# A change to a kernel

A Trainium2 kernel in Tile. Each change is traced through the code before it is run; then its result is given, and at the end why.

## The inputs

From the reference program:

~~~python
D_MODEL = 1024
BATCH = 1
SEQ = 1024
DEPTH = 1
CHUNK = 64
Q_BLOCK = 128
EPS = 1e-6
DA_HEADS = 4
DA_HEAD_DIM = 64
DA_V_DIM = 2 * DA_HEAD_DIM
DA_WIDTH = DA_HEADS * DA_V_DIM
ALIBI_MAX = 8.0
RET_HEADS = 4
RET_QK_DIM = 64
RET_V_DIM = 128
RET_WIDTH = RET_HEADS * RET_V_DIM
MIX_WIDTH = DA_WIDTH + RET_WIDTH
DA_Q_COLS = DA_HEADS * 2 * DA_HEAD_DIM
DA_K_COLS = DA_HEADS * 2 * DA_HEAD_DIM
DA_V_COLS = DA_WIDTH
RET_Q_COLS = RET_HEADS * RET_QK_DIM
RET_K_COLS = RET_HEADS * RET_QK_DIM
RET_V_COLS = RET_WIDTH
RET_G_COLS = RET_WIDTH
IN_COLS = DA_Q_COLS + DA_K_COLS + DA_V_COLS + RET_Q_COLS + RET_K_COLS + RET_V_COLS + RET_G_COLS
MOE_GROUPS = 4
MOE_EXPERTS_PER_GROUP = 8
MOE_EXPERTS = MOE_GROUPS * MOE_EXPERTS_PER_GROUP
MOE_TOP_K = 2
MOE_HIDDEN = 512
MOE_BLOCK = 128
N_MIXERS = 4
D_FF = 4 * D_MODEL
RMS_EPS = 1e-6
CONV_KERNEL = 31
SHORT_CONV = 3
FOX_HEADS = 16
FOX_HEAD_DIM = D_MODEL // FOX_HEADS
GLA_HEADS = 4
GLA_DK = D_MODEL // 2
GLA_DV = D_MODEL
def setup_inputs(seed=0):
    out = dict(first_inputs(seed))
    for name, value in second_inputs(seed + 1).items():
        if name != "x":
            out[name + "_2"] = value
    return out
def setup_inputs(seed=0):
    import zlib
    import numpy as np
    out = dict(_drawn_inputs(seed))
    spreads = {}
    factors = {'da_lambda_q2': 8.0,
     'router_group_b': 4.538,
     'router_expert_b': 3.091,
     'a_b_in_2': 4.532,
     'a_ln_b_2': 5.151,
     'a_b_out_2': 3.086}
    for name, (base, spread) in spreads.items():
        noise = np.random.default_rng([zlib.crc32(name.encode()), seed]).standard_normal(out[name].shape)
        drawn = base * np.exp(spread * noise) if base else spread * noise
        out[name] = __import__('jax').numpy.asarray(drawn.astype(out[name].dtype))
    for name, factor in factors.items():
        out[name] = (out[name] * factor).astype(out[name].dtype)
    return out
~~~

## The kernel

This version passes the check below. Parts that the changes do not touch are left out, as marked.

~~~python
import math
from contextlib import ExitStack
import concourse.bass as bass
import concourse.tile as tile
from concourse import mybir
F32 = mybir.dt.float32
F32R = mybir.dt.float32r
BF16 = mybir.dt.bfloat16
I32 = mybir.dt.int32
AF = mybir.ActivationFunctionType
ALU = mybir.AluOpType
AX = mybir.AxisListType
PSUM = bass.MemoryType.PSUM
DRAM = bass.MemoryType.DRAM
S = 1024
D = 1024
KT = D // 128
EPS = 1e-6
SLOPES = [2.0 ** (-8.0 * (h + 1) / 4) for h in range(4)]
LOG_GAMMA = [math.log1p(-(2.0 ** (-5.0 - h))) for h in range(4)]
RC = 256
def f32(ap):
    return ap.bitcast(F32)
class Ctx:
    pass
def mm3(nc, out, ah, al, bh, bl, first, last):
    nc.tensor.matmul(out, lhsT=ah, rhs=bh, start=first, stop=False)
    nc.tensor.matmul(out, lhsT=ah, rhs=bl, start=False, stop=False)
    nc.tensor.matmul(out, lhsT=al, rhs=bh, start=False, stop=last)
def split(nc, hi, lo, src):
    return nc.scalar.activation(hi, src, AF.Copy), nc.vector.tensor_tensor(lo, src, f32(hi), op=ALU.subtract)
# ... lines 32 to 54 left out
WP = 4
CM = 1.6
# ... lines 57 to 59 left out
def rstd_col(nc, c, out, m, t):
    V = nc.vector
    V.tensor_scalar(t.bitcast(I32), m.bitcast(I32), 1, None, op0=ALU.logical_shift_right)
    V.tensor_scalar(out.bitcast(I32), t.bitcast(I32), -1, 0x5F3759DF, op0=ALU.mult, op1=ALU.add)
    for _ in range(3):
        V.tensor_tensor(t, out, out, op=ALU.mult)
        V.scalar_tensor_tensor(t, t, -0.5, m, op0=ALU.mult, op1=ALU.mult)
        V.scalar_tensor_tensor(out, t, 1.5, out, op0=ALU.add, op1=ALU.mult)
def pipe(gens, late=0):
    live, todo = [], list(gens)
    while live or todo:
        if todo:
            live.insert(late * len(live), todo.pop(0))
        for t in list(live):
            if next(t, 0) == 0:
                live.remove(t)
        yield
def order(tc, ins, after, sync=False):
    kind = mybir.DependencyClass.Sync if sync else mybir.DependencyClass.NoSync
    tc.add_manual_dep(ins.ins, after.ins.name, mybir.DependencyInfo(kind, mybir.DependencyReason.DATA), reason="order")
def pooler(tc, ctx):
    return lambda n, b, **k: ctx.enter_context(tc.tile_pool(name=n, bufs=b, reuse_waits="tile", **k))
def columns(c, tc, dst, rows, ps, tag):
    nc = tc.nc
    n = rows.shape[0]
    pt = ps.tile([128, 512], F32, tag=tag, name="pcol")
    nc.tensor.transpose(pt[:, 0:n], rows, c.ident[:n, :n])
    nc.vector.tensor_copy(dst, pt[:, 0:n])
def phase1a(c, tc, a, mixT):
    nc = tc.nc
    A, V = nc.scalar, nc.vector
    with ExitStack() as ctx:
# ... lines 92 to 102 left out
        c.ones_mean = cst2.tile([128, 128], F32, name="ones_mean")
        V.memset(c.ones_mean, 1.0 / 128)
        c.eps2 = cst2.tile([128, 1], F32, name="eps2")
        V.memset(c.eps2, 2.0 * EPS)
        A.preload_act_table_set("natural_log_exp_and_others")
        def big(name, dt=F32R):
            return t4.tile([128, S], dt, tag="t4", name=name)
        gcol = cst.tile([128, KT], F32, name="gcol")
        grow = cst.tile([KT, 128], F32, name="grow")
        nc.sync.dma_start(out=grow, in_=a["attn_norm_g"].rearrange("o (k p) -> (o k) p", p=128))
        xhl = [c.xw.tile([128, 2, S], F32R, tag="xw", name="xhl") for _ in range(KT)]
        loaded = []
        def load_x():
            for i in range(len(loaded), len(loaded) + 4):
                x = big("x", F32)
                nc.sync.dma_start(out=x, in_=a["x"][0, i * 128:(i + 1) * 128, :])
                loaded.append(x)
# ... lines 120 to 125 left out
        W = {}
        def load_w(n):
            if n >= len(units) or n in W:
                return
            ct = units[n]
            st = stg.tile([128, KT, 128], F32, name="wst")
            nc.sync.dma_start(out=st, in_=a["w_in"][0][:, ct * 128:(ct + 1) * 128].rearrange("(k p) c -> p k c", p=128))
            wh = whl.tile([128, KT, 128], F32R, name="wh")
            wl = whl.tile([128, KT, 128], F32R, name="wl")
            split(nc, wh, wl, st)
            W[n] = wh, wl
# ... lines 137 to 140 left out
        def normed(half):
            xs = loaded[4 * half:4 * half + 4]
            for x in xs:
                sq = sp.tile([128, D], F32, tag="cs1", name="sq")
                ms = sm.tile([128, 1], F32, name="ms")
                rs = sm.tile([128, 2], F32, name="rs")
# ... lines 147 to 150 left out
            for k in range(KT):
                pt = ps.tile([128, 512], F32, tag="mm", name="pt")
# ... lines 153 to 159 left out
        sg = cst.tile([128, 1], F32, name="sg")
        nc.sync.dma_start(out=sg, in_=a["da_subln_g"].rearrange("o p -> p o"))
        lams = sp.tile([128, 4, 64], F32, tag="cs0", bufs=4, name="lams")
# ... lines 163 to 166 left out
        bias = cst.tile([128, 1024], F32, name="dist")
        nc.sync.dma_start(out=bias, in_=a["consts"][:, 128:1152])
        V.tensor_scalar(sg, sg, -0.8 * math.sqrt(2.0), None, op0=ALU.mult)
        lam = cst.tile([128, 4], F32, name="lam")
# ... lines 171 to 178 left out
        def load_out(n):
            while len(outs) < n:
                k = len(outs)
                st = stg.tile([128, KT, 128], F32, name="wst")
                nc.sync.dma_start(out=st.rearrange("p k c -> p (k c)"), in_=a["w_out"][0][k * 128:k * 128 + 128, :])
                outs.append(st)
        soon = []
        def flush():
            while soon:
                soon.pop(0)()
        def proj(first, evacs):
# ... lines 190 to 197 left out
            for at, (u, half) in enumerate(halves_):
# ... lines 199 to 203 left out
                p = ps.tile([128, 512], F32, tag="mm", name="pp")
# ... lines 205 to 213 left out
        def head_norms(parts, gain, tables=None):
            pm = ps_s.tile([128, 2, 512], F32, tag="S", name="pm")
            for z, (o, _, _) in enumerate(parts):
                sq = sp.tile([128, 512], F32, tag="cs0", bufs=4, name="osq")
                A.activation(sq, o, AF.Square)
                nc.tensor.matmul(pm[:, z], lhsT=c.ones_mean, rhs=sq, start=True, stop=True)
            r = sp.tile([128, 2, 512], F32, tag="cs1", name="ors")
            t = sp.tile([128, 2, 512], F32, tag="cs0", bufs=4, name="ort")
# ... lines 222 to 231 left out
        HALF = [slice(0, 512), slice(512, 1024)]
        def natural(vt, half, dst):
            pt = ps.tile([128, 4, 128], F32, tag="mm", name="pv")
            for j in range(4):
                nc.tensor.transpose(pt[:, j], vt[:, half * 512 + j * 128:half * 512 + (j + 1) * 128], c.ident)
            split(nc, dst[0], dst[1], pt)
        class DA:
            def __init__(s, h):
                s.h = h
            def evacs(s):
                s.Q0, s.Q1, s.K0, s.K1, s.L0, s.L1 = (big(n) for n in ("Q0", "Q1", "K0", "K1", "L0", "L1"))
                s.vh = t4.tile([128, 8, 128], F32R, tag="t4", name="vh")
                s.vl = t4.tile([128, 8, 128], F32R, tag="t4", name="vl")
                s.vt = big("vT", F32)
                sc = 0.125 / SLOPES[s.h]
                def evq(p, half):
                    o = slice(half * 512, half * 512 + 512)
                    A.activation(s.Q0[0:64, o], p[0:64], AF.Copy, scale=sc)
                    A.activation(s.Q1[64:128, o], p[64:128], AF.Copy, scale=sc)
                    V.scalar_tensor_tensor(s.Q0[64:128, o], p[0:64], sc, f32(s.Q0[0:64, o]),
                                           op0=ALU.mult, op1=ALU.subtract)
                    V.scalar_tensor_tensor(s.Q1[0:64, o], p[64:128], sc, f32(s.Q1[64:128, o]),
                                           op0=ALU.mult, op1=ALU.subtract)
                def evk(p, half):
                    o = slice(half * 512, half * 512 + 512)
                    A.activation(s.K0[0:64, o], p[0:64], AF.Copy)
                    A.activation(s.K1[64:128, o], p[64:128], AF.Copy)
                    for r in (slice(0, 64), slice(64, 128)):
                        V.tensor_tensor(s.L0[r, o], p[0:64], f32(s.K0[0:64, o]), op=ALU.subtract)
                        V.tensor_tensor(s.L1[r, o], p[64:128], f32(s.K1[64:128, o]), op=ALU.subtract)
                    A.activation(s.K0[64:128, o], p[0:64], AF.Copy)
                    A.activation(s.K1[0:64, o], p[64:128], AF.Copy)
                def evv(p, half):
                    o = slice(half * 512, half * 512 + 512)
                    A.activation(s.vt[:, o], p, AF.Copy)
                    soon.append(lambda: natural(s.vt, half, [t[:, 4 * half:4 * half + 4] for t in (s.vh, s.vl)]))
                return [evq, evk, evv]
            def scores(s, i):
                h = s.h
                K = (i + 1) * 128
                qs = slice(i * 128, (i + 1) * 128)
                l = sm.tile([128, 4], F32, name="l")
                pr = []
                for m in range(2):
                    p = ps_s.tile([128, 1024], F32, tag="S", name="S")
# ... lines 277 to 281 left out
                    e = sp.tile([128, 1024], F32, tag=f"cs{m}", name=f"s{m}", bufs=4 - 2 * m)
                    nm = sm.tile([128, 1], F32, name=f"nm{m}")
# ... lines 284 to 288 left out
            def diff(s, i):
                K = (i + 1) * 128
                pr, l = s.e.pop(i)
                V.reciprocal(l[:, 2:4], l[:, 0:2])
                V.tensor_tensor(l[:, 3:4], l[:, 3:4], lam, op=ALU.mult)
                V.tensor_scalar(pr[1][:, :K], pr[1][:, :K], l[:, 3:4], None, op0=ALU.mult)
                V.scalar_tensor_tensor(pr[0][:, :K], pr[0][:, :K], l[:, 2:3], pr[1][:, :K], op0=ALU.mult, op1=ALU.subtract)
                if i % 2 == 0:
                    nc.gpsimd.memset(pr[0][:, K:K + 128], 0.0)
                s.at[i] = pr[0]
            def turn(s, b, kk):
                pt = ps.tile([128, 2, 256], F32, tag="mm", name="pa")
                for j in range(2):
                    kt = 2 * kk + j
                    for z in range(2):
                        nc.tensor.transpose(pt[:, j, z * 128:(z + 1) * 128], s.at[2 * b + z][:, kt * 128:(kt + 1) * 128], c.ident)
                ah = ap.tile([128, 2, 256], F32R, name="ah")
                al = ap.tile([128, 2, 256], F32R, name="al")
                split(nc, ah, al, pt)
                s.aT[b, kk] = ah, al
            def av(s, b, kk):
                if kk == 0:
                    s.po = ps.tile([128, 256], F32, tag="mm", name="po")
                ah, al = s.aT.pop((b, kk))
                for j in range(2):
                    kt = 2 * kk + j
                    mm3(nc, s.po, s.vh[:, kt], s.vl[:, kt], ah[:, j], al[:, j], kt == 0, kt == 2 * b + 1)
                if kk == b:
                    A.activation(s.o[:, b * 256:(b + 1) * 256], s.po, AF.Copy)
# ... lines 318 to 321 left out
                def start():
                    s.o = big("o", F32)
# ... lines 324 to 335 left out
                def gain(o_, t, z):
                    V.scalar_tensor_tensor(o_, o_, sg, t, op0=ALU.mult, op1=ALU.mult)
                out.append((1.0, lambda: head_norms([(s.o[:, t], s.h, half) for half, t in enumerate(HALF)], gain)))
                return out
            def late(s, b):
                r = []
                for kk in range(b + 1):
                    r.append((0.45, lambda b=b, kk=kk: s.turn(b, kk)))
                    if kk:
                        r.append((0.65, lambda b=b, kk=kk - 1: s.av(b, kk)))
                r.append((0.65, lambda b=b: s.av(b, b)))
                return r
        class RET:
            def __init__(s, pr):
                s.pr = pr
            def evacs(s):
                pr = s.pr
                s.dec = t4.tile([128, 2, 512], F32, tag="t4", name="dec")
                nc.sync.dma_start(out=s.dec, in_=a["consts"][:, 1152 + 1024 * pr:2176 + 1024 * pr].rearrange("p (h c) -> p h c", h=2))
                s.qkd = t4.tile([128, 768], F32, tag="t4", name="qkd")
# ... lines 356 to 359 left out
                s.kdh = t4.tile([128, 8, 128], F32R, tag="t4", name="kdh")
                s.kdl = t4.tile([128, 8, 128], F32R, tag="t4", name="kdl")
                s.vh = [t4.tile([128, 4, 2, 128], F32R, tag="t4", name=f"rvh{z}") for z in range(2)]
                s.vl = [t4.tile([128, 4, 2, 128], F32R, tag="t4", name=f"rvl{z}") for z in range(2)]
                def evq(p, half):
                    o = slice(half * 512, half * 512 + 512)
                    split(nc, s.qh[:, o], s.ql[:, o], p)
                def evk(p, half):
# ... lines 368 to 371 left out
                    def turn():
                        pt = ps.tile([128, 4, 128], F32, tag="mm", name="pk")
                        for j in range(4):
                            nc.tensor.transpose(pt[:, j], s.kd[:, half * 512 + j * 128:half * 512 + (j + 1) * 128], c.ident)
                        kn = sp.tile([128, 4, 128], F32, tag="cs1", name="kn")
                        V.tensor_tensor(kn.rearrange("p (n j) d -> p n j d", j=2), pt.rearrange("p (n j) d -> p n j d", j=2),
                                        kdec[:, None].to_broadcast([128, 2, 2, 128]), op=ALU.mult)
                        split(nc, s.kdh[:, 4 * half:4 * half + 4], s.kdl[:, 4 * half:4 * half + 4], kn)
                    soon.append(turn)
                def evv(z):
                    vt = big("vT", F32)
                    def ev(p, half):
                        o = slice(half * 512, half * 512 + 512)
                        A.activation(vt[:, o], p, AF.Copy)
                        soon.append(lambda: natural(vt, half, [s.vh[half][:, :, z], s.vl[half][:, :, z]]))
                    return ev
                return [evq, evk, evv(0), evv(1)]
            def gates(s):
                s.g = [big(f"g{z}", F32) for z in range(2)]
                def ev(z):
                    def f(p, half):
                        c.last_silu = A.activation(s.g[z][:, half * 512:half * 512 + 512], p, AF.Silu)
                    return f
                return [ev(0), ev(1)]
            def intra(s, n, z):
                cs = slice(n * RC, (n + 1) * RC)
                r = slice(64 * z, 64 * z + 64)
                p = ps.tile([128, 2, RC], F32, tag="mm", name="pS")
# ... lines 400 to 402 left out
                t = sp.tile([128, 2, RC], F32, tag="cs0", bufs=4, name="rt")
                V.tensor_tensor(t, p, s.dec[:, z].rearrange("p (j c) -> p j c", j=2), op=ALU.mult)
                ah = ap.tile([128, 2, RC], F32R, name="ah")
                al = ap.tile([128, 2, RC], F32R, name="al")
                split(nc, ah, al, t)
                s.a[z] = ah, al
            def outer(s, n, z):
# ... lines 410 to 412 left out
                po = ps.tile([128, 2, 256], F32, tag="mm", name="po")
# ... lines 414 to 424 left out
            def state(s, n):
                pk = ps.tile([128, 2, 128], F32, tag="mm", name="pkv")
# ... lines 427 to 431 left out
                new = sm.tile([128, 128], F32, name="state", bufs=2)
# ... lines 433 to 439 left out
                sh = sm.tile([128, 128], F32R, name="sth", bufs=2)
                sl = sm.tile([128, 128], F32R, name="stl", bufs=2)
# ... lines 442 to 445 left out
                def start():
                    s.o = [big(f"ro{z}", F32) for z in range(2)]
                def shift():
                    s.st = s.new
# ... lines 450 to 460 left out
            def norms(s, half):
                ts = HALF[half]
                if half == 0:
                    s.tables = A.preload_act_table_set("natural_log_exp_and_others")
                    order(tc, s.tables, c.last_silu)
                def gain(o_, t, z):
                    V.scalar_tensor_tensor(o_, o_, -math.sqrt(2.0), t, op0=ALU.mult, op1=ALU.mult)
                    V.tensor_tensor(o_, o_, s.g[z][:, ts], op=ALU.mult)
                head_norms([(s.o[z][:, ts], 4 + 2 * s.pr + z, half) for z in range(2)], gain, s.tables)
# ... lines 470 to 476 left out
        def all_proj():
            for n, e in zip(first, evacs):
                yield from proj(n, e())
        P = all_proj()
        done = [-1.0]
        def advance():
            try:
                done[0] = next(P)
                return True
            except StopIteration:
                done[0] = 1e9
                return False
        need = {0: 2.5, 1: 5.5, 2: 8.5, 3: 11.5, 4: 15.5, 5: 21.5}
        credit = 0.0
        def half_norm():
            while done[0] < NEED0:
                advance()
            ret[1].norms(0)
        for g, who in enumerate(da + ret):
# ... lines 496 to 511 left out
            if g == 0:
# ... lines 513 to 519 left out
                c.cols = c.const.tile([128, 312], F32, name="cols")
# ... lines 521 to 530 left out
        for k in range(KT):
            load_out(k + 1)
            c.wo.append(c.xw.tile([128, 2, D], F32R, tag="xw", name="wo"))
            c.out_splits.append(split(nc, c.wo[k][:, 0], c.wo[k][:, 1], outs[k].rearrange("p k c -> p (k c)")))
        ret[1].norms(1)
def setup(c, tc, const, a):
    nc = tc.nc
    c.ident = const.tile([128, 128], F32, name="ident")
    nc.sync.dma_start(out=c.ident, in_=a["consts"][:, 0:128])
NT = 8
LATE = 1
BIG = 3.0e38
AHEAD = 1
YQ = 3
HQ = 0
THR = 5
N1 = 17
KI = 1
KL = 0
PK = 8
LD = 2
R1 = 12
R2 = 5
class Routing:
    def __init__(s, c, tc, pool, ps):
        s.c, s.tc, s.ps = c, tc, ps
        nc = tc.nc
        V = nc.vector
        rp = pool("rt", 1)
        s.rg = pool("rtg", 1)
        s.pt = pool("psrt", 1, space=PSUM).tile([CAP, 2, 32], F32, name="pt")
        T = lambda name, *sh, dt=F32: rp.tile([128, *sh], dt, name=name)
        tri = s.rg.tile([128, 128], F32, tag="R", name="tri")
# ... lines 564 to 578 left out
        c.wov = c.beyond.tile([128, NT, 32], F32, name="wov")
    def group(s, g, L):
        c, nc = s.c, s.tc.nc
        V = nc.vector
        T = lambda name, *sh, dt=F32: s.rg.tile([128, *sh], dt, name=name)
        def first_max(oh, v, n, mx):
            t = T("fmt", 2)
            V.tensor_tensor(oh, v, mx[..., None].to_broadcast([128, 2, n]), op=ALU.is_equal)
            V.tensor_tensor(oh, oh, s.down[:, None, 0:n].to_broadcast([128, 2, n]), op=ALU.mult)
            V.tensor_reduce(out=t, in_=oh, axis=AX.X, op=ALU.max)
            V.tensor_tensor(oh, oh, t[..., None].to_broadcast([128, 2, n]), op=ALU.is_equal)
        G = L[:, :, 0:4]
        E = L[:, :, 4:36].rearrange("p t (g e) -> p t g e", g=4)
# ... lines 592 to 609 left out
        M = T("M", 2, 2, 4, 8)
# ... lines 611 to 616 left out
        cum = s.rg.tile([128, 3, 32], BF16, name="cum", bufs=2)
# ... lines 618 to 622 left out
        pr = s.ps.tile([128, 2, 32], F32, tag="mm", name="pr")
# ... lines 624 to 626 left out
        if g == 3:
            s.pc = s.ps.tile([128, 32], F32, tag="mm", name="pc")
# ... lines 629 to 638 left out
        P = T("P", 2, 2, 2, 32)
# ... lines 640 to 647 left out
        R = s.rg.tile([128, 4, CAP], F32, tag="R", name="R")
# ... lines 649 to 660 left out
        for j in range(2):
            V.tensor_tensor(pm[:, j], M3[:, j], wo[:, j][..., None].to_broadcast([128, 2, 32]), op=ALU.mult)
        V.tensor_tensor(c.wov[:, 2 * g:2 * g + 2], pm[:, 0], pm[:, 1], op=ALU.add)
        yield
    def tables(s):
        c = s.c
        V = s.tc.nc.vector
        d = s.rg.tile([CAP, 32], F32, name="d")
        e = s.rg.tile([CAP, 32], F32, name="e")
        V.tensor_scalar(e, s.pt[:, 0], 0.5, 1.0e4, op0=ALU.is_lt, op1=ALU.mult)
        V.scalar_tensor_tensor(d, s.pt[:, 0], -1.0, e, op0=ALU.add, op1=ALU.add)
        c.src = c.rt.tile([CAP, 32], I32, name="src")
        c.routed = V.tensor_copy(c.src, d)
        c.sw = c.rt.tile([CAP, 32], F32, name="sw")
        V.tensor_copy(c.sw, s.pt[:, 1])
        c.count = c.rt.tile([128, 33], I32, name="count")
        V.tensor_copy(c.count[:, 0:32], s.pc)
        V.tensor_reduce(out=c.count[:, 32:33], in_=s.pc, axis=AX.X, op=ALU.max)
def phase1b(c, tc, a, mixT, h1, xn2):
    nc = tc.nc
    A, V = nc.scalar, nc.vector
    with ExitStack() as ctx:
        pool = pooler(tc, ctx)
        mxp = pool("mx", 2)
        cst = pool("p1bc", 1)
        xp = pool("xp", 2)
        xtp = pool("xtp", 1)
        sm = pool("smb", 4)
        ps = pool("psb", 3, space=PSUM)
        route = Routing(c, tc, pool, ps)
        psw = pool("psw", 4, space=PSUM)
        ld = {}
        c.loads = []
        def load(i):
            ts = slice(i * 128, i * 128 + 128)
            m = mxp.tile([128, KT, 128], F32, name="m")
            o = slice(i % 4 * 128, i % 4 * 128 + 128)
            nc.sync.dma_start(out=m, in_=mixT[i // 4][:, o].rearrange("(k p) t -> p k t", p=128))
            x = xp.tile([128, D], F32, name="xr")
            c.loads.append(nc.sync.dma_start(out=x, in_=a["x"][0, ts, :]))
            ld[i] = m, x
        load(0)
        gb = cst.tile([128, D], F32, name="ffng")
        g_ = a["ffn_norm_g"]
        nc.sync.dma_start(out=gb, in_=bass.AP(tensor=g_.tensor, offset=g_.offset, ap=[[0, 128], [1, D]]))
        wr = cst.tile([128, KT, 36], F32, name="wr")
        rb = cst.tile([128, 36], F32, name="rb")
        for o, n, name in ((0, 4, "group"), (4, 32, "expert")):
            nc.sync.dma_start(out=wr[:, :, o:o + n], in_=a[f"router_{name}_w"][0].rearrange("(k p) e -> p k e", p=128))
            b_ = a[f"router_{name}_b"]
            nc.sync.dma_start(out=rb[:, o:o + n], in_=bass.AP(tensor=b_.tensor, offset=b_.offset, ap=[[0, 128], [1, n]]))
        V.tensor_tensor(wr, wr, c.cols[:, 304:312][..., None].to_broadcast([128, KT, 36]), op=ALU.mult)
        group = {}
        class Tile:
            def __init__(t, i):
                t.i, t.ts = i, slice(i * 128, i * 128 + 128)
                m, t.x = ld.pop(i)
                t.mh = mxp.tile([128, KT, 128], F32R, name="mh")
                t.ml = m.bitcast(F32R)
                first = split(nc, t.mh, t.ml, m)
                if i == 0:
                    for later in c.out_splits[PK:]:
                        for z in range(2):
                            order(tc, later[z], first[z])
                if i < 7:
                    load(i + 1)
                if i % 2 == 0:
                    group[i // 2] = sm.tile([128, 2, 36], F32, name="L", bufs=2)
                t.L = group[i // 2]
                t.pw = [psw.tile([128, 512], F32, tag="mm", name="pw") for _ in range(2)]
            def out(t, nk):
                for n, k in nk:
                    ns = slice(n * 512, n * 512 + 512)
                    mm3(nc, t.pw[n], t.mh[:, k], t.ml[:, k], c.wo[k][:, 0, ns], c.wo[k][:, 1, ns], k == 0, k == KT - 1)
                    if k == KT - 1:
                        V.tensor_tensor(t.x[:, ns], t.x[:, ns], t.pw[n], op=ALU.add)
            def begin(t):
                t.xt = xtp.tile([128, KT, 128], F32, name="xt")
                t.xn = xp.tile([128, KT, 128], F32, name="xn", bufs=1)
                t.ms = sm.tile([128, 2], F32, name="ms")
                t.rs = sm.tile([128, 2], F32, name="rs")
            def turn(t, q, copy):
                pt = ps.tile([128, 4, 128], F32, tag="mm", name="px")
                for j in range(4):
                    nc.tensor.transpose(pt[:, j], t.x[:, (4 * q + j) * 128:(4 * q + j + 1) * 128], c.ident)
                copy(t.xt[:, 4 * q:4 * q + 4], pt)
            def rstd(t):
                V.tensor_scalar(t.ms[:, 0:1], t.ms[:, 0:1], 1.0 / D, EPS, op0=ALU.mult, op1=ALU.add)
                rstd_col(nc, c, t.rs[:, 0:1], t.ms[:, 0:1], t.rs[:, 1:2])
            def store(t):
                c.stored = nc.gpsimd.dma_start(out=xn2[t.ts, :], in_=t.xn.rearrange("t j p -> t (j p)"))
            def norm(t):
                t.begin()
                for q in range(2):
                    t.turn(q, lambda o, p: A.activation(o, p, AF.Copy))
                nc.gpsimd.dma_start(out=h1[t.ts, :], in_=t.x)
                A.activation(t.xn.rearrange("t j p -> t (j p)"), t.x, AF.Square, accum_out=t.ms[:, 0:1])
                t.rstd()
                V.scalar_tensor_tensor(t.xn.rearrange("t j p -> t p j"), t.x.rearrange("t (p j) -> t p j", j=KT),
                                       t.rs[:, 0:1], gb.rearrange("t (p j) -> t p j", j=KT),
                                       op0=ALU.mult, op1=ALU.mult)
                t.store()
            def logits(t, ks=range(KT)):
                if ks[0] == 0:
                    t.pl = ps.tile([128, 36], F32, tag="mm", name="pl")
                for k in ks:
                    nc.tensor.matmul(t.pl, lhsT=t.xt[:, k], rhs=wr[:, k], start=k == 0, stop=k == KT - 1)
                if ks[-1] == KT - 1:
                    V.scalar_tensor_tensor(t.L[:, t.i % 2], t.pl, t.rs[:, 0:1], rb, op0=ALU.mult, op1=ALU.add)
        half = [[(n, k) for k in range(KT)] for n in range(2)]
        last, groups = None, []
        def routing():
            for r in groups:
                next(r, None)
        new = Tile(0)
        for i in range(8):
            t = new
            t.out(half[0] if i else [(n, k) for k in range(KT) for n in range(2)])
            routing()
            if i < 7:
                new = Tile(i + 1)
            if last:
                last.norm()
            if 0 < i < 7:
                t.out(half[1])
            if i == 7:
                t.out(half[1][:3])
                t.begin()
                junk = mxp.tile([128, KT, 128], F32R, name="mh").bitcast(F32).rearrange("p k t -> p (k t)")
                t.turn(0, lambda o, p: A.activation(o, p, AF.Copy))
                A.activation(junk[:, 0:512], t.x[:, 0:512], AF.Square, accum_out=t.ms[:, 0:1])
                t.out(half[1][3:])
                A.activation(junk[:, 512:1024], t.x[:, 512:1024], AF.Square, accum_out=t.ms[:, 1:2])
            if last:
                last.logits()
                if last.i % 2:
                    groups.append(route.group(last.i // 2, last.L))
            routing()
            last = t
        t.logits(range(4))
        t.turn(1, V.tensor_copy)
        V.tensor_tensor(t.ms[:, 0:1], t.ms[:, 0:1], t.ms[:, 1:2], op=ALU.add)
        t.rstd()
        t.logits(range(4, 8))
        nc.gpsimd.tensor_tensor(t.xn.rearrange("t j p -> t p j"), t.x.rearrange("t (p j) -> t p j", j=KT),
                                gb.rearrange("t (p j) -> t p j", j=KT), op=ALU.mult)
        nc.gpsimd.dma_start(out=h1[t.ts, :], in_=t.x)
        xn = t.xn.rearrange("t j p -> t (j p)")
        A.activation(xn, xn, AF.Copy, scale=t.rs[:, 0:1])
        t.store()
        groups.append(route.group(3, t.L))
        for _ in range(8):
            routing()
CAP = 112
XG = 3
HOLD = [192 % (R1 + R2) % (R1 - 1) + z for z in range(2)]
USE = [(0, 0)] + [m for e in range(32) for m in ((e, 1), (e + 1, 0), (e, 2)) if m[0] < 32]
def expert_raw(c, tc, a, n):
    e, i = USE[n // 2]
    w = a[("expert_w_gate", "expert_w_up", "expert_w_down")[i]][0][e].rearrange("(p j) f -> p (j f)", p=128)
    z = n % (R1 + R2)
    t = (c.hold if z in HOLD else c.raw if z < R1 else c.raw2).tile([128, 2048], F32, tag="raw", name="raw")
    d = tc.nc.sync.dma_start(out=t, in_=w[:, n % 2 * 2048:n % 2 * 2048 + 2048])
    if c.sent:
        order(tc, d, c.sent[-1])
    if n < N1:
        order(tc, d, c.loads[min(LD + n // 2, 7)])
    elif n < R1 + R2:
        order(tc, d, c.first, True)
    else:
        order(tc, d, c.sent[-THR], True)
    c.sent.append(d)
    c.raws.append(t)
class Parts:
    def __init__(s, c, tc, a, pool):
        s.c, s.tc, s.a, s.pool = c, tc, a, pool
        s.place = {m: 4 * n for n, m in enumerate(USE)}
        s.parts, s.acts = [], []
    def after(s, ins, m, n):
        if n and m in s.place:
            n = min(s.place[m] + n, 4 * len(USE))
            s.upto(n)
            order(s.tc, ins(), s.acts[n - 1])
        else:
            ins()
    def quarter(s, m, q):
        n = s.place[m] + q
        s.upto(min(n + 1 + AHEAD, 4 * len(USE)))
        return s.parts[n]
    def upto(s, n):
        nc, raws = s.tc.nc, s.c.raws
        while len(s.parts) < n:
            z = len(s.parts)
            if z // 2 >= len(raws):
                expert_raw(s.c, s.tc, s.a, z // 2)
            th = s.pool.tile([128, 1024], F32R, tag="hl", name="wh")
            tl = s.pool.tile([128, 1024], F32R, tag="hl", name="wl")
            src = raws[z // 2][:, z % 2 * 1024:z % 2 * 1024 + 1024]
            s.acts.append(nc.scalar.activation(th, src, AF.Copy))
            lo = nc.vector.tensor_tensor(tl, src, f32(th), op=ALU.subtract)
            if z == 0:
                order(s.tc, lo, s.c.routed)
            s.parts.append((th, tl))
def gather(c, tc, xn2, e):
    return tc.nc.gpsimd.indirect_dma_start(out=c.xg[e % XG][:CAP], out_offset=None, in_=xn2,
                                           in_offset=bass.IndirectOffsetOnAxis(ap=c.src[:, e:e + 1], axis=0),
                                           bounds_check=S - 1, oob_is_err=False)
def phase2(c, tc, parts, xn2, h1):
    nc = tc.nc
    with ExitStack() as ctx:
        pool = pooler(tc, ctx)
        yp = pool("yp", 1)
        xtp = pool("xgt", 2)
        hp = pool("hp", 1)
        pst = pool("pst", 3, space=PSUM)
        psg = pool("psg", 3, space=PSUM)
        psy = pool("psy", 2, space=PSUM)
        turned = {}
        def turn(e):
            xh = xtp.tile([128, KT, CAP], F32R, name="xth")
            xl = xtp.tile([128, KT, CAP], F32R, name="xtl")
            for q in range(2):
                pt = pst.tile([128, 4, CAP], F32, tag="t", name="pt")
                for j in range(4):
                    last = nc.tensor.transpose(pt[:, j], c.xg[e % XG][:CAP, (4 * q + j) * 128:(4 * q + j + 1) * 128], c.ident[:CAP, :CAP])
                split(nc, xh[:, 4 * q:4 * q + 4], xl[:, 4 * q:4 * q + 4], pt)
            turned[e] = xh, xl
            return last
        pg = {}
        def project(e, i, z):
            if z == 0:
                pg[e, i] = psg.tile([CAP, 512], F32, tag="g", name="pg")
            xh, xl = turned[e]
            for j in range(4):
                if j % 2 == 0:
                    th, tl = parts.quarter((e, i), 2 * z + j // 2)
                k = 4 * z + j
                f = slice(j % 2 * 512, j % 2 * 512 + 512)
                mm3(nc, pg[e, i], xh[:, k], xl[:, k], th[:, f], tl[:, f], k == 0, k == KT - 1)
        def gate(e, z):
            if e < 32:
                project(e, 0, z)
        def last(y, py):
            c.h0 = c.hold.tile([128, 2, D], F32, tag="raw", name="h0")
            for i in range(2):
                nc.gpsimd.dma_start(out=c.h0[:, i], in_=h1[i * 128:i * 128 + 128, :])
            tok = hp.tile([CAP, 1], F32, name="tok")
            nc.vector.tensor_copy(tok, c.src[:, 31:32])
            oh = c.xg[32 % XG][:CAP, 0:256]
            nc.gpsimd.iota(oh, pattern=[[1, 256]], base=0, channel_multiplier=0, allow_small_or_imprecise_dtypes=True)
            nc.vector.tensor_scalar(oh, oh, tok, None, op0=ALU.is_equal)
            half = [slice(n * 512, n * 512 + 512) for n in range(2)]
            c.last = [nc.scalar.activation(y[:, o], py[n], AF.Copy, scale=c.sw[:, 31:32]) for n, o in enumerate(half)]
            for i in range(2):
                for o in half:
                    p = psg.tile([128, 512], F32, tag="g", name="pa")
                    nc.tensor.matmul(p, lhsT=oh[:, i * 128:i * 128 + 128], rhs=y[:, o], start=True, stop=True)
                    c.last.append(nc.vector.tensor_tensor(c.h0[:, i, o], c.h0[:, i, o], p, op=ALU.add))
        turn(0)
        gate(0, 0)
        gate(0, 1)
        for e in range(32):
            s = hp.tile([CAP, 512], F32, name="s")
            nc.scalar.activation(s, pg.pop((e, 0)), AF.Silu)
            if e + 1 < 32:
                turn(e + 1)
            if e + XG == 31:
                nc.gpsimd.memset(c.xg[31 % XG], 0.0)
            if e + XG < 32:
                gather(c, tc, xn2, e + XG)
            project(e, 1, 0)
            project(e, 1, 1)
            h = hp.tile([CAP, 4, 128], F32, name="h")
            nc.vector.tensor_tensor(h.rearrange("t j p -> t p j"), s.rearrange("t (p j) -> t p j", j=4),
                                    pg.pop((e, 1)).rearrange("t (p j) -> t p j", j=4), op=ALU.mult)
            gate(e + 1, 0)
            pt = pst.tile([128, 4, CAP], F32, tag="t", name="ph")
            for j in range(4):
                nc.tensor.transpose(pt[:, j], h[:, j], c.ident[:CAP, :CAP])
            hh = hp.tile([128, 4, CAP], F32R, name="hh")
            hl = hp.tile([128, 4, CAP], F32R, name="hl_")
            parts.after(lambda: nc.scalar.activation(hh, pt, AF.Copy), (e, 2), HQ)
            nc.vector.tensor_tensor(hl, pt, f32(hh), op=ALU.subtract)
            gate(e + 1, 1)
            py = [psy.tile([CAP, 512], F32, tag="y", name="py") for _ in range(2)]
            for z in range(2):
                ws = [parts.quarter((e, 2), 2 * z + k) for k in range(2)]
                for n, k in sorted([(n, k) for n in range(2) for k in range(2)], key=lambda v: v[e < 31]):
                    f = slice(n * 512, n * 512 + 512)
                    mm3(nc, py[n], hh[:, 2 * z + k], hl[:, 2 * z + k], ws[k][0][:, f], ws[k][1][:, f],
                        z + k == 0, z + k == 2)
            y = yp.tile([CAP, D], F32, name="y")
            if e == 31:
                last(y, py)
            else:
                for n in range(2):
                    o = slice(n * 512, n * 512 + 512)
                    parts.after(lambda: nc.scalar.activation(y[:, o], py[n], AF.Copy, scale=c.sw[:, e:e + 1]), (e + 1, 1), YQ + n)
            nc.gpsimd.indirect_dma_start(out=h1, out_offset=bass.IndirectOffsetOnAxis(ap=c.src[:, e:e + 1], axis=0),
                                         in_=y, in_offset=None, bounds_check=S - 1, oob_is_err=False,
                                         compute_op=ALU.add)
def overflow(c, tc, a, xn2, h1):
    nc = tc.nc
    wg, wu, wd = [a[f"expert_w_{n}"][0] for n in ("gate", "up", "down")]
    most = nc.values_load(c.count[0:1, 32:33], min_val=0, max_val=S)
    with tc.If(most > CAP):
        with ExitStack() as ctx:
            pool = pooler(tc, ctx)
            wp = pool("ow", 1)
            op = pool("oo", 1)
            ps = pool("po", 2, space=PSUM)
            with tc.For_i(0, 32) as e:
                n_e = nc.values_load(c.count[0:1, bass.ds(e, 1)], min_val=0, max_val=S)
                with tc.If(n_e > CAP):
                    col = op.tile([128, NT], F32, name="ocol")
                    nc.vector.tensor_copy(col, c.wov[:, :, bass.ds(e, 1)].rearrange("p t o -> p (t o)"))
                    for z in range(4):
                        f = slice(z * 128, z * 128 + 128)
                        ws = []
                        for w in (wg, wu):
                            ws.append(wp.tile([128, KT, 128], F32, name=f"ow{len(ws)}"))
                            nc.sync.dma_start(out=ws[-1], in_=w[bass.ds(e, 1)].rearrange("o (p j) f -> p (o j) f", p=128)[:, :, f])
                        down = wp.tile([128, D], F32, name="ow2")
                        nc.sync.dma_start(out=down, in_=wd[bass.ds(e, 1)].rearrange("o (j p) f -> p (o j) f", p=128)[:, z])
                        for t in range(NT):
                            ts = slice(t * 128, (t + 1) * 128)
                            x = op.tile([128, KT, 128], F32, tag="ox", name="ox")
                            nc.sync.dma_start(out=x, in_=xn2[ts, :].rearrange("t (j p) -> t j p", j=KT))
                            xT = op.tile([128, KT, 128], F32, tag="oxT", name="oxT")
                            for q in range(2):
                                pt = ps.tile([128, 4, 128], F32, tag="opt", name="opt")
                                for j in range(4):
                                    nc.tensor.transpose(pt[:, j], x[:, 4 * q + j], c.ident)
                                nc.vector.tensor_copy(xT[:, 4 * q:4 * q + 4], pt)
                            pg = []
                            for i in range(2):
                                pg.append(ps.tile([128, 128], F32, name=f"opg{i}", bufs=1))
                                for k in range(KT):
                                    nc.tensor.matmul(pg[i], lhsT=xT[:, k], rhs=ws[i][:, k], start=k == 0, stop=k == KT - 1)
                            s = op.tile([128, 128], F32, tag="ox", name="os")
                            nc.scalar.activation(s, pg[0], AF.Silu)
                            h = op.tile([128, 128], F32, tag="oxT", name="oh")
                            nc.vector.tensor_tensor(h, s, pg[1], op=ALU.mult)
                            hT = op.tile([128, 128], F32, tag="ox", name="ohT")
                            pt = ps.tile([128, 128], F32, tag="opt", name="opt")
                            nc.tensor.transpose(pt, h, c.ident)
                            nc.vector.tensor_copy(hT, pt)
                            py = []
                            for n in range(2):
                                py.append(ps.tile([128, 512], F32, name=f"opy{n}", bufs=1))
                                nc.tensor.matmul(py[n], lhsT=hT, rhs=down[:, n * 512:n * 512 + 512], start=True, stop=True)
                            y = op.tile([128, D], F32, tag="ox", name="oy")
                            nc.sync.dma_start(out=y, in_=h1[ts, :])
                            for n in range(2):
                                ns = slice(n * 512, n * 512 + 512)
                                nc.vector.scalar_tensor_tensor(y[:, ns], py[n], col[:, t:t + 1], y[:, ns], op0=ALU.mult, op1=ALU.add)
                            nc.sync.dma_start(out=h1[ts, :], in_=y)
BLOCKS = [(0, 4), (4, 8)]
NB = 512
FT = 32
PE_TAPS = 0
LEAD = 3.0
EX = 1
POOL_W = range(4, 16)
POOL_TAP = 2.0
POOL_CT = (4,)
FW = 2
KO = 0
WA = 1
HK = (1,3,5,7)
ORD = (0,0,1,0,1)
class Timed:
    def __init__(s, tc, eng, cost):
        s.tc, s.eng, s.cost, s.t, s.after = tc, eng, cost, 0.0, None
    def __getattr__(s, name):
        f = getattr(s.eng, name)
        def call(*args, **kw):
            s.t += s.cost(name, args[0] if args else kw["out"])
            return s.placed(f(*args, **kw))
        return call
    def placed(s, ins):
        if s.after is not None:
            order(s.tc, ins, s.after)
        s.last = ins
        return ins
    def hold(s):
        s.after = s.last
def free_size(ap):
    n = 1
    for d in ap.shape[1:]:
        n *= d
    return n
class Counted:
    def __init__(s, tc):
        s.nc = nc = tc.nc
        s.tensor = Timed(tc, nc.tensor, lambda name, out: 0.109 if name == "transpose" else free_size(out) / 2370)
        s.scalar = Timed(tc, nc.scalar, lambda name, out: 0.0)
        s.vector = Timed(tc, nc.vector, lambda name, out: (free_size(out) * (0.52 if name == "tensor_scalar" else 1.042)
                                                           + (130 if name == "scalar_tensor_tensor" else 66)) / 1000)
    def __getattr__(s, name):
        return getattr(s.nc, name)
    def level(s):
        s.tensor.t = s.vector.t = 0.0
    def lag(s):
        return s.tensor.t - s.vector.t
def phase3(c, tc, a, h1, x2d, out):
    nc = Counted(tc)
    A, V = nc.scalar, nc.vector
    with ExitStack() as ctx:
        pool = pooler(tc, ctx)
        rawp = pool("raw3", 3, side="right")
        w8 = pool("w8", 7, side="right")
        pairs = [0]
        rowp = pool("row3", 1, side="right")
        xp = pool("x3", 1)
        cst = pool("p3c", 1)
        gp = [pool("g30", 8), pool("g31", 8)]
        tp = [pool("t30", 2), pool("t31", 2)]
        sm = pool("sm3", 4)
        psw = pool("ps3w", 4, space=PSUM)
        psm = pool("ps3m", 2, space=PSUM)
        psl = pool("ps3l", 2, space=PSUM)
        def bank(p, name, shape=(128, 512)):
            return p.tile(list(shape), F32, tag="mm", name=name)
        def pair(name, dt=F32):
            pairs[0] += 1
            held = pairs[0] % 9 in (8, 0)
            return (c.hold if held else w8).tile([128, 2, 1024], dt, tag="raw" if held else "w8", name=name)
        def row(name, eng=nc.gpsimd):
            t = rowp.tile([128, D], F32, tag="row", name="row")
            ap = a[name]
            eng.dma_start(out=t, in_=bass.AP(tensor=ap.tensor, offset=ap.offset, ap=[[0, 128], [1, D]]))
            return t
# ... lines 1094 to 1096 left out
        def w_cols(w, c0, n, k0=0, k1=8):
            items.append(w[0][k0 * 128:k1 * 128, c0:c0 + n].rearrange("(k p) c -> p k c", p=128))
        def w_rows(w, r0, nr, c0, n):
            items.append(w[0][r0 * 128:(r0 + nr) * 128, c0:c0 + n].rearrange("(k p) c -> p k c", p=128))
# ... lines 1101 to 1103 left out
        def out_items():
            n = len(items)
            for q in range(4):
                for z in range(2):
                    w_cols(a["a_w_out_2"], q * 256, 256, 4 * z, 4 * z + 4)
            return n
        def mlp_items(q):
            n = len(items)
            for f in range(4):
                w_cols(a["mlp_w1_2"], (4 * q + f) * 128, 128)
            for n_ in range(2):
                for f in range(2):
                    w_rows(a["mlp_w2_2"], 4 * q + 2 * f, 2, n_ * 512, 512)
            return n
        NQ = FT // 4
        LAST = NQ - 1
        I_OUT, I_MLP = [out_items()], [[mlp_items(q) for q in range(LAST)]]
# ... lines 1121 to 1124 left out
        def ahead(n):
            while len(raws) < min(n, len(items)):
                src = items[len(raws)]
                raw = rawp.tile([128, 1024], F32, name="raw")
                nc.sync.dma_start(out=raw.rearrange("p (k c) -> p k c", k=src.shape[1]), in_=src)
                raws.append(raw)
# ... lines 1131 to 1151 left out
        def conv_steps(b, ct, g):
            end = g[:, 30:30 + NB]
            if b == 0 and ct in POOL_CT:
                t = tp[b].tile([128, NB], F32, name=f"cv{b}")
                A.activation(t, g[:, 0:NB], AF.Identity, scale=cw[:, 0, ct:ct + 1], bias=cb[:, ct:ct + 1])
                yield
                for k in range(1, 31):
                    u = tp[1].tile([128, NB], F32, tag="cv1", name="u")
# ... lines 1160 to 1167 left out
            else:
                t = tp[b].tile([128, NB], F32, name=f"cv{b}")
            for k in range(m):
                dg = sm.tile([128, 128], F32, tag="dg", name="dg")
# ... lines 1172 to 1198 left out
        def load(n):
            if n < 4:
                ld[n] = pair("h")
                for z in range(2):
                    i = 2 * n + z
                    nc.gpsimd.dma_start(out=ld[n][:, z], in_=h1[i * 128:i * 128 + 128, :])
# ... lines 1205 to 1207 left out
        X = [[xp.tile([128, 8, NB], F32R, name=f"x{z}{b}") for z in ("h", "l")] for b in range(2)]
        g = [[None] * 8, [None] * 8]
        halo = cst.tile([128, 8, 30], F32, name="halo")
        junk = cst.tile([128, D], BF16, name="junk")
        def diagonal(r):
            dg = sm.tile([128, 128], F32, tag="dg", name="dg")
            V.tensor_scalar(dg, c.ident, r, None, op0=ALU.mult)
            return dg
        def turned(b, o, k, ys, dgs, gain, pt):
            for j, (y, dg) in enumerate(zip(ys, dgs)):
                nc.tensor.matmul(pt[:, j * 128:j * 128 + 128], lhsT=y[:, k * 128:(k + 1) * 128], rhs=dg, start=True, stop=True)
            A.activation(X[b][0][:, k, o], pt, AF.Copy, scale=gain[:, k:k + 1])
            return V.scalar_tensor_tensor(X[b][1][:, k, o], pt, gain[:, k:k + 1], f32(X[b][0][:, k, o]),
                                          op0=ALU.mult, op1=ALU.subtract)
        def where(i):
            b = i // 4
            return b, slice((i - 4 * b) * 128, (i - 4 * b) * 128 + 128)
        def first_norms(n):
            ms = sm.tile([128, 2, 2], F32, name="ms2")
            rs = sm.tile([128, 2, 2, 2], F32, name="rs2")
# ... lines 1228 to 1251 left out
        def a_in(ct, b, lo=0, hi=NB):
            n = hi - lo
            w = [weights(2 * ct + z) for z in range(2)]
            if g[b][ct] is None:
                g[b][ct] = gp[b].tile([128, NB + 30], F32, tag="g", name="g")
# ... lines 1257 to 1270 left out
            sg = sm.tile([128, 512], F32, tag="w", bufs=3, name="sig")
# ... lines 1272 to 1284 left out
        def ln(b):
            st = sm.tile([128, 4, 2, 6], F32, name="bst", bufs=1)
            mv = sm.tile([128, 4, 2], F32, name="mv", bufs=1)
            rs = sm.tile([128, 3, 4, 1], F32, name="rsl", bufs=1)
# ... lines 1289 to 1309 left out
            for k in range(8):
# ... lines 1311 to 1313 left out
                s = sm.tile([128, NB], F32, tag="w", bufs=3, name="ss")
# ... lines 1315 to 1326 left out
        def a_out(b):
# ... lines 1328 to 1334 left out
            ms = sm.tile([128, 4], F32, name="ms")
            rs = sm.tile([128, 2, 4], F32, name="rs")
# ... lines 1337 to 1340 left out
                def part(i, k):
                    _, o = where(i)
                    wh, wl = w[k // 4]
                    mm3(nc, ps_[i - 4 * b], X[b][0][:, k, o], X[b][1][:, k, o], wh[:, k % 4], wl[:, k % 4], k == 0, k == 7)
# ... lines 1345 to 1368 left out
        def hidden(b, odd):
            p = tp[b] if odd else gp[b]
            w = NB if odd else NB + 30
            return [p.tile([128, w], F32R, tag=f"cv{b}" if odd else "g", name="hid") for _ in range(2)]
        count = [0, 0]
        def mlp(b, q):
            n = I_MLP[b][q]
            hid = []
            for f in range(4):
# ... lines 1378 to 1384 left out
                r = sm.tile([128, 512], F32, tag="w", bufs=3, name="relu")
# ... lines 1386 to 1403 left out
        def run(gen, *how):
            for _ in gen:
                if how:
                    pump(*how)
# ... lines 1408 to 1428 left out
        def rest():
            for ct in (6, 7):
                yield from a_in(ct, 1)
# ... lines 1432 to 1477 left out
def model(tc, a, out):
    c = Ctx()
    with ExitStack() as ctx:
        dram = ctx.enter_context(tc.tile_pool(name="dram", bufs=1, space=DRAM))
        c.const = ctx.enter_context(tc.tile_pool(name="const", bufs=1))
        mixT = [dram.tile([D, S // 2], F32, name=f"mixT{z}") for z in range(2)]
        h1 = dram.tile([S, D], F32, name="h1")
        xn2 = dram.tile([S, D], F32, name="xn2")
        x2d = dram.tile([S, D], F32, name="x2d")
        setup(c, tc, c.const, a)
        with ExitStack() as mid:
# ... lines 1489 to 1503 left out
            c.xg = [xg.tile([128, D], F32, name=f"xg{z}") for z in range(XG)]
# ... lines 1505 to 1516 left out
_INS = ['x', 'attn_norm_g', 'w_in', 'da_lambda_q1', 'da_lambda_k1', 'da_lambda_q2', 'da_lambda_k2', 'da_subln_g',
# ... lines 1518 to 1521 left out
_OUTS = [((1, 1024, 1024), 'float32')]
def kernel(**inputs):
# ... lines 1524 to 1528 left out
    data = {name: _np.ascontiguousarray(inputs[name]) for name in _INS}
    data['final_norm_g'] = data['final_norm_g'][None]
    data['consts'] = host_consts()
    for name, v in data.items():
        arrays[f"in_{name}_dram"] = v
        args[name] = nc.dram_tensor(f"in_{name}_dram", v.shape, mybir.dt.from_np(v.dtype), kind="ExternalInput").ap()
    shape, dtype = _OUTS[0]
    out = nc.dram_tensor("out_0_dram", shape, F32, kind="ExternalOutput").ap()
# ... lines 1537 to 1541 left out
~~~

## The check

Each version is built for the chip and then run in the instruction-level simulator with its race detector on. The run must end, and the outputs must be finite and agree with the reference within bounds. A version can fail by a data race, a semaphore race, a deadlock, NaN or inf, wrong values, a read of memory that it has not written, or a refusal by the build. The simulator fills memory that was never written with NaN and refuses most reads of bytes that still belong to an earlier tile. Tile gives a tile its slot at its first write; tiles of one tag take their slots in the order in which the code first writes them, while other ready work may be reordered; a deadlock over slots is found when the kernel is built. The race detector takes semaphore waits and drains, with what follows from them, as order. Queue order serves between TensorE's matmuls and transposes, except in the row-tile case below; on another engine it does not order a compute instruction's write after an earlier compute instruction's read, whatever the distance. It also counts as data races, when nothing orders them, two engines on one PSUM bank and 32-partition quadrant, reads included; two matmuls from different row tiles of one tiling mode into one bank and quadrant; and two Pool instructions in which different Q7 cores both read or both write the same 16 partitions, the cores being counted from each operand's start partition. A wait on an engine's compute instruction covers its earlier compute instructions. Most reads of SBUF or PSUM bytes last written under another tensor's name are refused, padding included.

## Change 1, to the kernel above

~~~diff
--- before.py
+++ after.py
@@ -858,7 +858,7 @@
             src = raws[z // 2][:, z % 2 * 1024:z % 2 * 1024 + 1024]
             s.acts.append(nc.scalar.activation(th, src, AF.Copy))
             lo = nc.vector.tensor_tensor(tl, src, f32(th), op=ALU.subtract)
-            if z == 0:
+            if z < 4:
                 order(s.tc, lo, s.c.routed)
             s.parts.append((th, tl))
 def gather(c, tc, xn2, e):
@@ -888,7 +888,7 @@
             return last
         pg = {}
         def project(e, i, z):
-            if z == 0:
+            if z < 4:
                 pg[e, i] = psg.tile([CAP, 512], F32, tag="g", name="pg")
             xh, xl = turned[e]
             for j in range(4):
~~~

### Trace

1. The diff, hunk by hunk.
 - Hunk 1, `Parts.upto`: `if z == 0` becomes `if z < 4`. The low halves `tl` of parts 0 to 3 get an `order` edge after `s.c.routed`. No buffer, shape or tag changes.
 - Hunk 2, `project`: `if z == 0` becomes `if z < 4` around `pg[e, i] = psg.tile([CAP, 512], F32, tag="g", name="pg")`. It touches pool `psg` (3 slots, one bank each), tag `g`, and the dictionary `pg`.

2. Hunk 1, is each name defined?
 - `c.routed = V.tensor_copy(c.src, d)` is set in `Routing.tables`. The edge for z = 0 already reads `s.c.routed`, and z = 1, 2, 3 are built later in the same loop `while len(s.parts) < n`, so the attribute exists.

3. Hunk 1, can it close a cycle?
 - `order` without `sync` gives a NoSync edge. Both ends are VectorE instructions: `lo` and the copy into `c.src`.
 - `routed` depends on `d`, which comes from `s.pt`, filled by the routing groups. None of these printed instructions reads `th`, `tl` or a raw expert tile.
 - The ScalarE copy into part 0's `th` is not held by the edge; the copies of parts 1 to 3 come after the previous part's `lo` in tag `hl`. Raw loads 0 and 1 feed parts 0 to 3, and their slots are first reused at n = 17 and beyond, which routing does not need.
 - The change adds the edge to three more subtractions, which the order within tag `hl` already puts after part 0's. The call sites in `model` are left out, but z = 0 already carries the same edge and the later ones follow it. This closes.

4. Hunk 2, the values of z.
 - The callers are `gate(0, 0)`, `gate(0, 1)`, `gate(e + 1, 0)`, `gate(e + 1, 1)`, `project(e, 1, 0)` and `project(e, 1, 1)`. So z is only 0 or 1, and `z < 4` is always true. The inner `k = 4 * z + j` runs 0..3 and then 4..7.

5. First trip by hand, e = 0, i = 0.
 - z = 0: tile A is created. k = 0 has `start=True`, and k = 1, 2, 3 accumulate. `last` is `k == KT - 1`, false throughout.
 - z = 1: tile B replaces A in `pg[0, 0]`. k = 4 passes `first = (k == 0)`, which is False. All twelve matmuls of k = 4..7 into B therefore run with `start=False`.
 - Then `nc.scalar.activation(s, pg.pop((e, 0)), AF.Silu)` reads B. A is never read, so the products of k = 0..3 are lost.

6. Does the second tile land on the first one's bank?
 - Tag `g` has three slots, and B is first written right after A's last matmul. With a released slot given at once it could in principle be A's own.
 - In that case the sum would be complete in the bytes, but under an earlier tile's ownership. With free slots in rotation B has another bank. Neither case gives B a `start=True` matmul.

7. What does the first matmul into B meet?
 - The Trainium skill's PSUM page states that a matmul without `first_mm` adds where the written bit is set and overwrites where it is clear, and that bits outlive the tensors on a bank.
 - Pools before phase 2 fill all eight banks: `psb` 3, `psrt` 1, `psw` 4. `psg` follows `pst` 3. If banks are handed out in order, its slots are banks 3, 4 and 5, of which 4 and 5 held `pw` tiles with 512 columns.
 - The last `mm3` group there left the bits set over all 512 columns and all quadrants. So k = 4 into B adds onto the out-projection values of `pw`. That add reads bytes last written under another tile.

8. A middle trip, e = 5, i = 1.
 - z = 0 starts a tile afresh and z = 1 takes another one with no start. Its slot's last user was a `pg` tile of 512 columns on 112 partitions, bits set. The add again takes in an earlier tile's sum.
 - The last trip, e = 31, does the same for `project(31, 1, 1)`. Afterwards `pa` tiles in `last` use `start=True` and are sound.

9. Slots: can the extra tiles deadlock?
 - For e = 0 the first writes are A, B, C (i = 1, z = 0), D (i = 1, z = 1). A and C are freed by their own last matmul. B is freed by the Silu and D by the multiply into `h`. Each release depends only on earlier work, so three slots suffice.

10. Races: could the add race with the old reader?
 - Slot reuse makes B wait for the release of the former tile, and Tile orders bank users. Nothing unordered appears in the printed lines.

11. Operands: `[CAP, 512]` fp32 is 2 KiB, one bank, and the matmul forms are unchanged. No build refusal shows.

12. Weighing.
 - Hunk 1 is harmless. Hunk 2 is a certain fault: the second half of every gate and up product goes to a fresh tile with no start, and the first half is dropped.
 - The first thing met is the accumulate onto stale bytes of an earlier tile, which falls under a read of another tile's data. If the simulator lets the add through, the Silu takes a wrong sum and the outputs are finite but wrong, which is the runner-up. NaN would need never-written PSUM and is less likely, since all banks were used before. The forecast is a refused read of another tile's bytes.

Verdict before the run: it reads memory that it has not written, or goes out of bounds (chance of passing: 2 in 100).

### Result

The version read memory that it had not written, or went out of bounds.

~~~text
RuntimeError: Attempt to read data for psum tensor pg_7119 (id: 528) accessed memory that's potentially conflicting with
  - pw_4947 (line 730, 
~~~

## Trying a fix

Steps 5 to 7 found this fault: the tile made at z = 1 gets no `start=True` matmul, so its first product adds onto older bytes. The message, cut after "line 730, ", names that tile as `pg_7119` and the earlier one as `pw_4947`, the out-projection tile. The repair has to keep one tile for both halves.

~~~diff
--- before.py
+++ after.py
@@ -889,5 +889,5 @@
         pg = {}
         def project(e, i, z):
-            if z < 4:
+            if z == 0:
                 pg[e, i] = psg.tile([CAP, 512], F32, tag="g", name="pg")
             xh, xl = turned[e]
~~~

With one `pg` tile per (e, i), k = 0 starts the group and k = 1 to 7 accumulate in it, so no matmul adds onto `pw` bytes and the Silu reads the full sum. The other hunk stays: three more NoSync edges between VectorE instructions, after `s.c.routed`. The remaining risk is a cycle, if left-out code in `model` makes routing wait on parts 1 to 3; the existing edge at z = 0 makes that unlikely. Chance of passing: 93 in 100.

The patched version passed the check.

The pass confirms that the `z` = 0 condition in `project` cures the fault; the patched version was not run on a chip. It gives up that hunk whole and keeps the three edges in `upto`, which only this run carried to the end and which look harmless. "The repair has to keep one tile" is too strong: a start at `k` = 4 and an addition of both tiles could also serve. The forecast's remark on `model` guessed at left-out lines.

## Why change 1 failed

The Trainium skill's PSUM page gives the deciding rule: without `first_mm` a matmul adds where the written bit is set. The checker adds its own: most reads of bytes that still belong to an earlier tile are refused, this add's among them. Before the change, one tile over both halves put `start=True` ahead of every add. A chip would be harmed too (not run): it raises no error, adds stale sums where bits are set, and loses `k` = 0..3.

The trace in hindsight. The forecast was right, by the real cause. Step 5 decided it, by running both `z` trips; step 7 then named `pw` as the old owner.

Step 6 left open whether the second tile might land on the first one's bank; on the reported access it did not. Step 7's banks 3, 4 and 5 rest on a guess about hand-out order; the message agrees with it but prints no bank. Step 3 rests on unprinted call sites in `model` and unprinted raw pool sizes; the patched version keeps `if z < 4:` in `upto`, so those edges build and run. The second fault, the dropped half of each product, is absent from the patched version.

To carry over. When a change moves or widens the condition that creates a PSUM accumulator, run each call that shares the accumulator and check that the first matmul into every new tile has `start=True`, or adds onto zeros written there for it, or finds its written bits cleared by an earlier start in that bank and quadrant. Check also that the evacuation reads every tile that holds some of the terms.
